# A change to a kernel

A Trainium2 kernel in raw Bass. Each change is traced through the code before it is run; then its result is given, and at the end why.

## The inputs

From the reference program:

~~~python
D_MODEL = 1024
BATCH = 1
SEQ = 512
DEPTH = 2
N_MEM = 256
N_EVEN = (DEPTH + 1) // 2
N_ODD = DEPTH // 2
ALPHA = (2.0 * DEPTH) ** 0.25
BETA = (8.0 * DEPTH) ** -0.25
LN_EPS = 1e-5
NEG = -1e30
POOL_WIDTH = D_MODEL // 2
POOL_WINDOWS = (2, 4, 8, 16)
POOL_GROUP = POOL_WIDTH // len(POOL_WINDOWS)
NSA_HEADS = 8
NSA_KV_HEADS = 2
NSA_HEAD_DIM = (D_MODEL // 2) // NSA_HEADS
NSA_GROUP = NSA_HEADS // NSA_KV_HEADS
CMP_BLOCK = 32
CMP_STRIDE = 16
SEL_BLOCK = 64
SEL_COUNT = 16
WINDOW = 512
Q_BLOCK = 128
N_BRANCH = 3
FORCE_SCORE = 1e4
ROPE_THETA = 500000.0
ROT_DIM = NSA_HEAD_DIM // 4
Q_WIDTH = NSA_HEADS * NSA_HEAD_DIM
KV_WIDTH = NSA_KV_HEADS * NSA_HEAD_DIM
GATE_WIDTH = NSA_HEADS * N_BRANCH
EVEN_SPLITS = (POOL_WIDTH, Q_WIDTH, GATE_WIDTH) + (KV_WIDTH,) * (2 * N_BRANCH)
EVEN_IN_WIDTH = sum(EVEN_SPLITS)
RNN_WIDTH = 1280
RNN_BLOCKS = 10
RNN_BLOCK_W = RNN_WIDTH // RNN_BLOCKS
CONV_WIDTH = 4
LRU_C = 8.0
X_HEADS = 4
X_HEAD_DIM = D_MODEL // X_HEADS
~~~

The reference program's inputs, by name, type and shape:

~~~text
x: float32 [1, 512, 1024]
mem: float32 [1, 256, 1024]
positions: int32 [1, 512]
e_w_in: float32 [1, 1024, 1816]
e_pool_w: float32 [1, 4, 128, 128]
e_pool_scale: float32 [1, 512]
e_cmp_pos_k: float32 [1, 32, 64]
e_cmp_pos_v: float32 [1, 32, 64]
e_cmp_wk: float32 [1, 2048, 64]
e_cmp_wv: float32 [1, 2048, 64]
e_w_out: float32 [1, 1024, 1024]
o_w_in: float32 [1, 1024, 2560]
o_conv_w: float32 [1, 4, 1280]
o_conv_b: float32 [1, 1280]
o_wa: float32 [1, 10, 128, 128]
o_ba: float32 [1, 1280]
o_wx: float32 [1, 10, 128, 128]
o_bx: float32 [1, 1280]
o_lambda: float32 [1, 1280]
o_w_out: float32 [1, 1280, 1024]
x_wq: float32 [2, 1024, 1024]
x_wkv: float32 [2, 1024, 2048]
x_wo: float32 [2, 1024, 1024]
f_w_up: float32 [2, 1024, 5632]
f_w_down: float32 [2, 2816, 1024]
ln_g: float32 [2, 3, 1024]
ln_b: float32 [2, 3, 1024]
~~~

## The kernel

This version passes the check below. Parts that the changes do not touch are left out, as marked.

~~~python
from contextlib import ExitStack
import numpy as np
import concourse.bass as bass
from concourse import mybir
F32 = mybir.dt.float32
F32R = mybir.dt.float32r
BF16 = mybir.dt.bfloat16
I32 = mybir.dt.int32
ALU = mybir.AluOpType
ACT = mybir.ActivationFunctionType
AX = mybir.AxisListType
P = 128
D = 1024
KT = D // P
SEQ = 512
TT = SEQ // P
MEM = 256
MT = MEM // P
DEPTH = 2
ALPHA = (2.0 * DEPTH) ** 0.25
EPS = 1e-5
NEG = -1e30
WINDOWS = (2, 4, 8, 16)
HEADS, KV_HEADS, HD = 8, 2, 64
GROUP = HEADS // KV_HEADS
GATES = HEADS * 3
CMP_BLOCK, CMP_STRIDE = 32, 16
NCMP = (SEQ - CMP_BLOCK) // CMP_STRIDE + 1
ROT = HD // 4
HALF = ROT // 2
RNN = 1280
RT = RNN // P
X_HEADS, X_HD = 4, D // 4
FFN = 2816
FT = FFN // P
PAD = 16
CONV = 4
COLS = 512
BANK = 512
RING = 4
C_ID = 0
C_CAUSAL = C_ID + P
C_PINV = C_CAUSAL + P
C_INVF = C_PINV + 4 * PAD
C_CMASK = C_INVF + HALF
C_ROWOK = C_CMASK + TT * 32
C_END = C_ROWOK + TT
V_POSK, V_POSV = 0, CMP_BLOCK
V_PSCALE = 2 * CMP_BLOCK
V_CONVW = V_PSCALE + 4
V_CONVB = V_CONVW + CONV * RT
V_BA = V_CONVB + RT
V_BX = V_BA + RT
V_LAM = V_BX + RT
V_END = V_LAM + RT
E_Q = 512
E_GATE = 1024
E_KV = E_GATE + GATES
E_KS = E_KV + 256
# ... lines 60 to 101 left out
PLAN = plan_groups()
INDEX = {name: i for i, (name, _, _, _) in enumerate(PLAN)}
CHUNK0 = {name: sum(k for _, k, _, _ in PLAN[:i]) for name, i in INDEX.items()}
ACT_BEFORE = {name: sum(a for _, _, a, _ in PLAN[:i]) for name, i in INDEX.items()}
DVE_BEFORE = {name: sum(v for _, _, _, v in PLAN[:i]) for name, i in INDEX.items()}
ACT_AFTER = {name: ACT_BEFORE[name] + PLAN[i][2] for name, i in INDEX.items()}
DVE_AFTER = {name: DVE_BEFORE[name] + PLAN[i][3] for name, i in INDEX.items()}
RG_SETS = [(6, 4, "oin0", 0), (2, 4, "oin1", 0), (0, 2, "oin2", 2)]
GATE_SETS = [(8, 2, "oin2"), (4, 4, "oin3"), (0, 4, "oin4")]
OIN_COL = [2048, 1536, 1024, 512, 0]
BRANCHES = ("sel", "win", "cmp")
UNITS = [(qb, g, b) for qb in range(TT) for g in range(KV_HEADS) for b in BRANCHES]
def unit_blocks(u):
    qb, _, b = UNITS[u]
    return 1 if b == "cmp" else qb + 1
PT_BEFORE = [sum(unit_blocks(v) for v in range(u)) for u in range(len(UNITS) + 1)]
def hybrid_trunk(nc, a, out):
    ctx = ExitStack()
    with ctx:
        def at(name, shape, dt, offset):
            return nc.alloc_sbuf_tensor_at(name, shape, dt, offset=offset)
        cur = [16512]
        def place(name, shape, dt):
            n = int(np.prod(shape[1:])) * mybir.dt.size(dt)
            o = cur[0]
            cur[0] += (n + 31) // 32 * 32
            return at(name, shape, dt, o), o
        x_res, _ = place("x_res", [P, TT, D], F32)
        fm_hi, _ = place("fm_hi", [P, KT, SEQ], F32R)
        fm_lo, _ = place("fm_lo", [P, KT, SEQ], F32R)
        w_raw, _ = place("w_raw", [P, RING, COLS], F32)
        w_hi, _ = place("w_hi", [P, RING, COLS], F32R)
        w_lo, _ = place("w_lo", [P, RING, COLS], F32R)
        k_mem, _ = place("k_mem", [P, KT, MEM], F32)
        v_mem, o_v = place("v_mem", [P, MT, D], F32)
        consts, _ = place("consts", [P, C_END], F32)
        chan, _ = place("chan", [P, V_END], F32)
        ident_b, _ = place("ident_b", [P, P], BF16)
        causal_b, _ = place("causal_b", [P, P], BF16)
        cmask_b, _ = place("cmask_b", [P, TT, 32], BF16)
        stats, _ = place("stats", [P, TT, 2, 6], F32)
        mv, _ = place("mv", [P, TT, 2], F32)
        lnc, _ = place("lnc", [P, 4, TT], F32)
        negmax, _ = place("negmax", [P, 2, 4], F32)
        rowsum, _ = place("rowsum", [P, 2, 4], F32)
        weight, _ = place("weight", [P, 2, 4], F32)
        gates, _ = place("gates", [P, TT, GATES], F32)
        kcT, _ = place("kcT", [P, KV_HEADS, NCMP], F32)
        vc_tok, _ = place("vc_tok", [NCMP, KV_HEADS * HD], F32)
        trig, _ = place("trig", [P, 2, TT + 1, HALF], F32)
        lru_c, _ = place("lru_c", [P, 2, RT], F32)
        ln_g, o_ln = place("ln_g", [P, D], F32)
        ln_b, _ = place("ln_b", [P, D], F32)
        cur[0] = o_ln + 10 * 2 * P * 4
        m0 = cur[0]
        mem_hi, _ = place("mem_hi", [P, KT, MEM], F32R)
        mem_lo, _ = place("mem_lo", [P, KT, MEM], F32R)
        G = cur[0]
# ... lines 160 to 194 left out
        R = m0
        x_pad = at("x_pad", [P, 4, CONV - 1 + SEQ], F32, R)
        xc = at("xc", [P, 4, SEQ], F32, R + 8256)
        ra = at("ra", [P, 4, SEQ], F32, R + 8256 + 8192)
# ... lines 199 to 208 left out
        ps = ctx.enter_context(nc.psum_tensor("ps", [P, 8, BANK], F32))
        def sem(name):
            return ctx.enter_context(nc.semaphore(name))
        w_landed = [sem(f"w_landed{i}") for i in range(RING)]
# ... lines 213 to 216 left out
        w_rounded, w_split, w_used = sem("w_rounded"), sem("w_split"), sem("w_used")
# ... lines 218 to 235 left out
        def chunk_sources():
            def rows(w, k, cols, n):
                return [(w[k * P:(k + 1) * P, cols:cols + n], 0, n)]
            for name, steps, _, _ in PLAN:
                for k in range(steps):
                    kind, n = name.split("_")[0], int(name.split("_")[1]) if "_" in name else 0
                    if name in ("ein0", "ein1"):
                        yield rows(a["e_w_in"][0], k, 512 * int(name[3]), 512)
                    elif name == "ein2":
                        yield rows(a["e_w_in"][0], k, E_KS, 512)
                    elif name == "ein3":
                        yield rows(a["e_w_in"][0], k, E_GATE, GATES + 256)
                    elif name[:4] == "eout":
# ... lines 249 to 257 left out
                    elif kind[0] == "q":
                        yield rows(a["x_wq"][int(kind[1])], k, 512 * n, 512)
                    elif kind[:2] == "wo":
                        yield rows(a["x_wo"][int(kind[2])], k, 512 * n, 512)
                    elif kind[:2] == "dn":
                        yield rows(a["f_w_down"][int(kind[2])], k, 512 * n, 512)
                    else:
# ... lines 265 to 268 left out
        CHUNKS = list(chunk_sources())
        LANDS = [0] * RING
        LANDED = []
        for c, pieces in enumerate(CHUNKS):
            LANDS[c % RING] += 16 * len(pieces)
            LANDED.append(LANDS[c % RING])
        WIDTH = [sum(n for _, _, n in pieces) for pieces in CHUNKS]
        TURNED = {}
        for name, steps, na, nd in PLAN:
            if steps == 0 and "attn" not in name:
                TURNED[name] = len(TURNED) + 1
        @block.sync
        def _(sp):
# ... lines 282 to 300 left out
            def weights(first, last):
                for c in range(first, last):
                    if c >= RING:
                        sp.wait_ge(w_split, c - RING + 1)
                    for src, o, n in CHUNKS[c]:
                        sp.dma_start(w_raw[:, c % RING, o:o + n], src).then_inc(w_landed[c % RING], 16)
            def ln_params(l, i):
                sp.dma_start(ln_g[:, :], a["ln_g"][l, i].partition_broadcast(P)).then_inc(s_lnp, 16)
                sp.dma_start(ln_b[:, :], a["ln_b"][l, i].partition_broadcast(P)).then_inc(s_lnp, 16)
            weights(0, CHUNK0["ein1"])
            for half in (0, 1):
                for n, name in enumerate(("e_cmp_wk", "e_cmp_wv")):
# ... lines 313 to 315 left out
            ln_params(0, 0)
            weights(CHUNK0["ein1"], CHUNK0["k0_0"])
            sp.wait_ge(evac_d, DVE_AFTER["to"])
            sp.dma_start(mem_tok[:, :, :], a["mem"][0].rearrange("(t p) d -> p t d", p=P)).then_inc(s_mem, 16)
            weights(CHUNK0["k0_0"], CHUNK0["q0_1"])
            sp.wait_ge(x_ready, TT * 1)
            ln_params(0, 1)
            weights(CHUNK0["q0_1"], CHUNK0["up0_1"])
            sp.wait_ge(x_ready, TT * 2)
            ln_params(0, 2)
            weights(CHUNK0["up0_1"], CHUNK0["oin1"])
            sp.wait_ge(x_ready, TT * 3)
            sp.dma_start(w_gates[:, 0, :, :], a["o_wa"][0].rearrange("h i j -> i h j")).then_inc(s_wgates, 16)
            sp.dma_start(w_gates[:, 1, :, :], a["o_wx"][0].rearrange("h i j -> i h j")).then_inc(s_wgates, 16)
            sp.dma_start(posb[:, :], a["positions"][0].partition_broadcast(P)).then_inc(s_posb, 16)
            weights(CHUNK0["oin1"], CHUNK0["oout0"])
            sp.wait_ge(filled, TURNED["ia2"])
            ln_params(1, 0)
            weights(CHUNK0["oout0"], CHUNK0["q1_1"])
            sp.wait_ge(x_ready, TT * 4)
            ln_params(1, 1)
            weights(CHUNK0["q1_1"], CHUNK0["up1_1"])
            sp.wait_ge(x_ready, TT * 5)
            ln_params(1, 2)
            weights(CHUNK0["up1_1"], len(CHUNKS))
            for t in range(TT):
                sp.wait_ge(x_ready, TT * 5 + t + 1)
                sp.dma_start(out[0, t * P:(t + 1) * P, :], x_res[:, t, :]).then_inc(s_out, 16)
            sp.wait_ge(s_out, 16 * TT)
        @block.gpsimd
        def _(pool):
            for c in range(len(CHUNKS)):
                s, n = c % RING, WIDTH[c]
                pool.wait_ge(w_landed[s], LANDED[c])
                if c >= RING:
                    pool.wait_ge(w_used, c - RING + 1)
                nc.gpsimd.tensor_copy(w_hi[:, s, :n], w_raw[:, s, :n]).then_inc(w_rounded, 1)
                pool.wait_ge(w_rounded, c + 1)
                nc.gpsimd.tensor_tensor(w_lo[:, s, :n], w_raw[:, s, :n], w_hi[:, s, :n].bitcast(F32),
                                        ALU.subtract).then_inc(w_split, 1)
        @block.tensor
        def _(pe):
            def begin(name):
                i = INDEX[name]
                if i >= 2:
                    before = PLAN[i - 2][0]
                    evacuated(before)
                return 4 * (i % 2)
            def evacuated(name):
                if ACT_AFTER[name]:
                    pe.wait_ge(evac_a, ACT_AFTER[name])
                if DVE_AFTER[name]:
                    pe.wait_ge(evac_d, DVE_AFTER[name])
            def passes(outp, k, steps, w, x, w_first):
                for n, (i, j) in enumerate(((0, 0), (0, 1), (1, 0))):
                    lhsT, rhs = (w[i], x[j]) if w_first else (x[j], w[i])
                    last = nc.tensor.matmul(outp, lhsT, rhs, start=(k == 0 and n == 0),
                                            stop=(k == steps - 1 and n == 2))
                return last
            def turn(out_, in_, n=P):
                return nc.tensor.transpose(out_, in_, ident[0:n, 0:n])
            def turn_tokens(name, tok, tiles):
                b0 = begin(name)
                for i, t in enumerate(tiles):
                    for k in range(KT):
                        last = turn(ps[:, b0 + 2 * i + k // 4, (k % 4) * P:(k % 4 + 1) * P], tok[:, t, k * P:(k + 1) * P])
                last.then_inc(filled, 1)
            fm = (fm_hi, fm_lo)
            mem = (mem_hi, mem_lo)
            def product(name, act, tokens, feature_major, col0=(0, P, 2 * P, 3 * P)):
                b0, steps = begin(name), PLAN[INDEX[name]][1]
                hi, lo = act
                for k in range(steps):
                    c = CHUNK0[name] + k
                    s, n = c % RING, WIDTH[c]
                    pe.wait_ge(w_split, c + 1)
                    nb = len(col0) if feature_major else tokens // P
                    for j in range(nb):
                        if feature_major:
                            w = [w_[:, s, col0[j]:col0[j] + P] for w_ in (w_hi, w_lo)]
                            last = passes(ps[:, b0 + j, :tokens], k, steps, w, (hi[:, k, :], lo[:, k, :]), True)
                        else:
                            x = [x_[:, k, j * P:(j + 1) * P] for x_ in (hi, lo)]
                            last = passes(ps[:, b0 + j, :n], k, steps, (w_hi[:, s, :n], w_lo[:, s, :n]), x, False)
                    last.then_inc(w_used, 1)
            pe.wait_ge(s_consts, 16)
            pe.wait_ge(s_x[0], 16)
# ... lines 403 to 406 left out
            turn_tokens("x1", x_res, (2, 3))
            b0 = begin("small")
            pe.wait_ge(s_rows, 16 * (5 + CONV + 4))
            turn(ps[:, b0, V_POSK:V_POSK + CMP_BLOCK], rows_posk[:, :, :].rearrange("l a d -> l (a d)"), CMP_BLOCK)
# ... lines 411 to 413 left out
            evacuated("x1")
            product("ein0", fm, SEQ, True)
            product("ein1", fm, SEQ, False)
            product("ein2", fm, SEQ, False)
            product("ein3", fm, SEQ, True, (0, GATES, GATES + P))
            b0 = begin("mix")
            pe.wait_ge(s_poolw, 16)
            pe.wait_ge(pooled_ready, 4)
            for g in range(4):
                last = nc.tensor.matmul(ps[:, b0 + g, :], pool_w[:, g, :], pool_in[:, g, PAD:], start=True, stop=True)
            last.then_inc(filled, 1)
            b0 = begin("tq")
            pe.wait_ge(q_ready, 1)
            for j in range(4):
                for t in range(TT):
                    last = turn(ps[:, b0 + j, t * P:(t + 1) * P], q_tok[:, t, j * P:(j + 1) * P])
            last.then_inc(filled, 1)
            b0 = begin("tk")
            pe.wait_ge(kdup_ready, 2)
            for b in (0, 1):
# ... lines 434 to 437 left out
            last.then_inc(filled, 1)
            b0 = begin("cmp")
            pe.wait_ge(rawpos_ready, 4)
            pe.wait_ge(s_cmpw, 64)
# ... lines 442 to 450 left out
            last.then_inc(filled, 1)
            b0 = begin("tkc")
            pe.wait_ge(kcdup_ready, 1)
            for g in range(KV_HEADS):
                last = turn(ps[:, b0 + g, 0:NCMP], kc_dup[:, g, :, :].rearrange("p a d -> p (a d)"), NCMP)
            last.then_inc(filled, 1)
            evacuated("tkc")
            pe.wait_ge(tables_ready, 3)
            def scores(u):
                qb, g, b = UNITS[u]
                if u:
                    pe.wait_ge(exped, u)
                n = NCMP if b == "cmp" else (qb + 1) * P
                for r in range(GROUP):
                    hh = g * GROUP + r
# ... lines 466 to 514 left out
            product("eout0", fm, SEQ, False)
            product("eout1", fm, SEQ, False)
            pe.wait_ge(s_mem, 16)
            turn_tokens("tm", mem_tok, (0, 1))
# ... lines 519 to 523 left out
            for l in range(DEPTH):
                if l:
                    def recurrence_gates(n):
                        first, tiles, _, _ = RG_SETS[n]
                        pe.wait_ge(s_wgates, 32)
                        pe.wait_ge(conv_ready, sum(s[1] for s in RG_SETS[:n + 1]))
                        for i, kind in enumerate(("ra", "ia")):
                            b0 = begin(f"{kind}{n}")
                            for j in range(tiles):
                                last = nc.tensor.matmul(ps[:, b0 + j, :], w_gates[:, i, first + j, :], xc[:, j, :],
                                                        start=True, stop=True)
                            last.then_inc(filled, 1)
                    product("oin0", fm, SEQ, True)
                    product("oin1", fm, SEQ, True)
                    recurrence_gates(0)
                    product("oin2", fm, SEQ, True)
                    recurrence_gates(1)
                    product("oin3", fm, SEQ, True)
# ... lines 542 to 544 left out
                    product("oout0", (y_hi, y_lo), SEQ, False)
                    product("oout1", (y_hi, y_lo), SEQ, False)
                def turn_normed(i):
                    for n in (0, 1):
                        pe.wait_ge(x_ready, TT * (3 * l + i) + 2 * n + 2)
                        turn_tokens(f"ln{l}{i}_{n}", x_res, (2 * n, 2 * n + 1))
                    evacuated(f"ln{l}{i}_1")
                turn_normed(0)
                product(f"q{l}_0", fm, SEQ, True)
                product(f"q{l}_1", fm, SEQ, True)
                evacuated(f"q{l}_1")
                def x_scores(u):
                    v = l * TT + u
                    if u >= 2:
                        pe.wait_ge(x_exped, v - 1)
                    for r in range(X_HEADS):
                        for k in (0, 1):
                            last = nc.tensor.matmul(ps[:, 2 * (u % 2) + r // 2, (r % 2) * MEM:(r % 2 + 1) * MEM],
                                                    q_x[:, 2 * r + k, u * P:(u + 1) * P], k_mem[:, 2 * r + k, :],
                                                    start=(k == 0), stop=(k == 1))
                    last.then_inc(x_scored, 1)
# ... lines 566 to 580 left out
                for n in (0, 1):
                    b0 = 4 * (INDEX[f"xo{l}_{n}"] % 2)
                    for j in range(4):
                        r = 2 * n + j // 2
# ... lines 585 to 588 left out
                    last.then_inc(filled, 1)
                evacuated(f"xo{l}_1")
                product(f"wo{l}_0", fm, SEQ, False)
                product(f"wo{l}_1", fm, SEQ, False)
                if l == 0:
                    product("k1_0", mem, MEM, True)
# ... lines 595 to 598 left out
                pe.wait_ge(g_ready, (l + 1) * FT)
                product(f"dn{l}_0", (g_hi, g_lo), SEQ, False)
                product(f"dn{l}_1", (g_hi, g_lo), SEQ, False)
                if l == 0:
                    product("v1_0", mem, MEM, False)
                    product("v1_1", mem, MEM, False)
                    turn_normed(2)
        def group_filled(eng, name):
            if PLAN[INDEX[name]][1]:
                eng.wait_ge(w_used, CHUNK0[name] + PLAN[INDEX[name]][1])
            else:
                eng.wait_ge(filled, TURNED[name])
        def bank(name, j):
            return ps[:, 4 * (INDEX[name] % 2) + j, :]
        def fm_target(tile_hi, name, j):
            t, k = 2 * int(name[-1] if name != "tm" else 0) + j // 2, 4 * (j % 2)
            return tile_hi[:, k:k + 4, t * P:(t + 1) * P]
        def quarter(p):
            return p.rearrange("p (k s) -> p k s", s=P)
        @block.scalar
        def _(act):
            chain = [0]
            def settle(ins):
                chain[0] += 1
                ins.then_inc(a_chain, 1)
                act.wait_ge(a_chain, chain[0])
            def turn_evac(name, hi):
                group_filled(act, name)
                for j in range(4):
                    nc.scalar.activation(fm_target(hi, name, j), quarter(bank(name, j)), ACT.Copy).then_inc(evac_a, 1)
            turn_evac("x0", fm_hi)
            turn_evac("x1", fm_hi)
            group_filled(act, "small")
            nc.scalar.activation(chan[:, :], bank("small", 0)[:, 0:V_END], ACT.Copy).then_inc(evac_a, 1)
            act.wait_ge(ang_ready, 1)
            nc.scalar.activation(trig[:, 1, :, :].rearrange("p t f -> p (t f)"), ang[:, 0, :], ACT.Sin).then_inc(trig_ready, 1)
            nc.scalar.activation(trig[:, 0, :, :].rearrange("p t f -> p (t f)"), ang[:, 1, :], ACT.Sin).then_inc(trig_ready, 1)
            act.wait_ge(sp_ready, 1)
            nc.scalar.activation(lru_c[:, 1, :], lru_c[:, 0, :], ACT.Exp).then_inc(sp_exp, 1)
            act.wait_ge(pads_ready, 1)
            group_filled(act, "ein0")
            for j in range(4):
                nc.scalar.activation(pool_in[:, j, PAD:], bank("ein0", j), ACT.Copy).then_inc(evac_a, 1)
            group_filled(act, "ein1")
            for j in range(4):
                nc.scalar.activation(q_tok[:, j, :], bank("ein1", j), ACT.Copy, scale=HD ** -0.5).then_inc(evac_a, 1)
            group_filled(act, "ein2")
            for j in range(4):
                nc.scalar.activation(kv_tok[:, j, :], bank("ein2", j), ACT.Copy).then_inc(evac_a, 1)
            group_filled(act, "ein3")
            nc.scalar.activation(gateT[:, :], bank("ein3", 0)[0:GATES, :], ACT.Sigmoid).then_inc(evac_a, 1)
            for n in (0, 1):
                nc.scalar.activation(raw_cmp[:, n, :], bank("ein3", 1 + n), ACT.Copy).then_inc(evac_a, 1)
            group_filled(act, "mix")
            for j in range(4):
                nc.scalar.activation(fm_hi[:, j, :], bank("mix", j), ACT.Copy,
                                     scale=chan[:, V_PSCALE + j:V_PSCALE + j + 1]).then_inc(evac_a, 1)
            group_filled(act, "tq")
            for j in range(4):
                nc.scalar.activation(qT[:, j, :], bank("tq", j), ACT.Copy).then_inc(evac_a, 1)
            group_filled(act, "tk")
            for j in range(4):
                nc.scalar.activation(kT[:, j // 2, j % 2, :], bank("tk", j), ACT.Copy).then_inc(evac_a, 1)
            group_filled(act, "cmp")
            b0 = 4 * (INDEX["cmp"] % 2)
            cmp_banks = ps[0:NCMP, b0:b0 + 2, :]
            nc.scalar.activation(kc_tok[:, :, :], cmp_banks[:, :, 0:HD], ACT.Copy).then_inc(evac_a, 1)
            nc.scalar.activation(vc_tok[:, :].rearrange("n (g d) -> n g d", d=HD), cmp_banks[:, :, HD:2 * HD], ACT.Copy).then_inc(evac_a, 1)
            nc.scalar.activation(gates[:, :, :].rearrange("p t c -> p (t c)"), bank("cmp", 2)[:, 0:TT * GATES], ACT.Copy).then_inc(evac_a, 1)
            group_filled(act, "tkc")
            for g in range(KV_HEADS):
                nc.scalar.activation(kcT[:, g, :], bank("tkc", g)[:, 0:NCMP], ACT.Copy).then_inc(evac_a, 1)
            def exps(u):
                qb, g, b = UNITS[u]
                n = NCMP if b == "cmp" else (qb + 1) * P
                act.wait_ge(maxed, u + 1)
                if u >= 2:
                    act.wait_ge(turned, PT_BEFORE[u - 1])
                for r in range(GROUP):
                    last = nc.scalar.activation(probs[:, u % 2, r, :n], ps[:, r, :n], ACT.Exp,
                                                bias=negmax[:, u % 2, r:r + 1], accum_out=rowsum[:, u % 2, r:r + 1])
                last.then_inc(exped, 1)
            exps(0)
            for u in range(len(UNITS)):
                if u + 1 < len(UNITS):
                    exps(u + 1)
                n = NCMP if UNITS[u][2] == "cmp" else P
                if u:
                    act.wait_ge(pv_done, u)
                for kb in range(unit_blocks(u)):
                    i = PT_BEFORE[u] + kb
                    if i % 2:
                        act.wait_ge(turned, i + 1)
                        nc.scalar.activation(probsT[0:n, kb, :], ps[0:n, 5, :], ACT.Copy).then_inc(pt_a, 1)
            group_filled(act, "to")
            for t in range(TT):
                nc.scalar.activation(fm_hi[:, 4:8, t * P:(t + 1) * P], quarter(bank("to", t)), ACT.Copy).then_inc(evac_a, 1)
            turn_evac("tm", mem_hi)
            def keys_evac(l):
                for n in (0, 1):
                    group_filled(act, f"k{l}_{n}")
                    for j in range(4):
                        nc.scalar.activation(k_mem[:, 4 * n + j, :], bank(f"k{l}_{n}", j)[:, :MEM], ACT.Copy).then_inc(evac_a, 1)
            def values_evac(l):
                for n in (0, 1):
                    group_filled(act, f"v{l}_{n}")
                    for m in range(MT):
                        nc.scalar.activation(v_mem[:, m, 512 * n:512 * (n + 1)], bank(f"v{l}_{n}", m), ACT.Copy).then_inc(evac_a, 1)
            def norm(l, i):
                v = 3 * l + i
                act.wait_ge(ln_var, v + 1)
                nc.scalar.activation(lnc[:, 1, :], lnc[:, 0, :], ACT.Sqrt).then_inc(ln_sd, 1)
                act.wait_ge(ln_coef, v + 1)
                for t in range(TT):
                    nc.scalar.activation(x_res[:, t, :], x_res[:, t, :], ACT.Identity, scale=lnc[:, 2, t:t + 1],
                                         bias=lnc[:, 3, t:t + 1]).then_inc(ln_norm, 1)
            def norm_turned(l, i):
                turn_evac(f"ln{l}{i}_0", fm_hi)
                turn_evac(f"ln{l}{i}_1", fm_hi)
            for l in range(DEPTH):
                if l:
                    gates_done = [0]
                    def gate_evac(n):
                        first, tiles, name = GATE_SETS[n]
                        if name != "oin2":
                            group_filled(act, name)
                        for j in range(tiles):
                            i = gates_done[0]
                            nc.scalar.activation(gg[:, :], bank(name, j), ACT.Gelu_apprx_tanh).then_inc(evac_a, 1)
                            act.wait_ge(gg_used, i + 1)
                            nc.scalar.activation(y_hi[:, first + j, :], h[:, first + j, :], ACT.Copy).then_inc(y_hi_ready, 1)
                            gates_done[0] += 1
                    def x_evac(n):
                        first, tiles, name, b = RG_SETS[n]
                        if n:
                            act.wait_ge(conv_ready, sum(s[1] for s in RG_SETS[:n]))
                        else:
                            act.wait_ge(pads_ready, 2)
                        group_filled(act, name)
                        for j in range(tiles):
                            nc.scalar.activation(x_pad[:, j, CONV - 1:], bank(name, b + j), ACT.Copy).then_inc(evac_a, 1)
                    def lru(n):
                        first, tiles, _, _ = RG_SETS[n]
                        done = sum(s[1] for s in RG_SETS[:n])
                        if n:
                            act.wait_ge(h_ready, done)
                        group_filled(act, f"ra{n}")
                        for j in range(tiles):
                            nc.scalar.activation(ra[:, j, :], bank(f"ra{n}", j), ACT.Sigmoid,
                                                 bias=chan[:, V_BA + first + j:V_BA + first + j + 1]).then_inc(evac_a, 1)
                        group_filled(act, f"ia{n}")
                        for j in range(tiles):
                            nc.scalar.activation(ib[:, j, :], bank(f"ia{n}", j), ACT.Sigmoid,
                                                 bias=chan[:, V_BX + first + j:V_BX + first + j + 1]).then_inc(evac_a, 1)
                        act.wait_ge(evac_a, ACT_AFTER[f"ra{n}"])
                        act.wait_ge(lru_ready, 1)
                        for j in range(tiles):
                            last = nc.scalar.activation(tm[:, j, :], ra[:, j, :], ACT.Tanh, scale=lru_c[:, 0, first + j:first + j + 1])
                        settle(last)
                        for j in range(tiles):
                            nc.scalar.activation(ra[:, j, :], ra[:, j, :], ACT.Exp,
                                                 scale=lru_c[:, 1, first + j:first + j + 1]).then_inc(ta_ready, 1)
                        for j in range(tiles):
                            act.wait_ge(m2_ready, done + j + 1)
                            nc.scalar.activation(tm[:, j, :], tm[:, j, :], ACT.Sqrt).then_inc(mult_ready, 1)
                    x_evac(0)
                    x_evac(1)
                    lru(0)
                    group_filled(act, "oin2")
                    gate_evac(0)
                    x_evac(2)
                    lru(1)
                    gate_evac(1)
                    lru(2)
                    gate_evac(2)
                norm(l, 0)
                if l == 0:
                    keys_evac(0)
                    values_evac(0)
                norm_turned(l, 0)
                for n in (0, 1):
                    group_filled(act, f"q{l}_{n}")
                    for j in range(4):
                        nc.scalar.activation(q_x[:, 4 * n + j, :], bank(f"q{l}_{n}", j), ACT.Copy, scale=X_HD ** -0.5).then_inc(evac_a, 1)
                def x_exps(u):
                    v = l * TT + u
                    act.wait_ge(x_maxed, v + 1)
                    if u >= 2:
                        act.wait_ge(x_turned, MT * (v - 1))
                    for r in range(X_HEADS):
                        c0 = (r % 2) * MEM
                        last = nc.scalar.activation(px[:, u % 2, r, :], ps[:, 2 * (u % 2) + r // 2, c0:c0 + MEM], ACT.Exp,
                                                    bias=negmax[:, u % 2, r:r + 1], accum_out=rowsum[:, u % 2, r:r + 1])
                    last.then_inc(x_exped, 1)
                x_exps(0)
                for u in range(TT):
                    if u + 1 < TT:
                        x_exps(u + 1)
                    act.wait_ge(x_turned, MT * (l * TT + u) + 2)
                    nc.scalar.activation(pxT[:, 1, :, u * P:(u + 1) * P], quarter(ps[:, 5, :]), ACT.Copy).then_inc(xpt_a, 1)
                for n in (0, 1):
                    group_filled(act, f"xo{l}_{n}")
                    for j in range(4):
                        nc.scalar.activation(fm_hi[:, 4 * n + j, :], bank(f"xo{l}_{n}", j), ACT.Copy).then_inc(evac_a, 1)
                norm(l, 1)
                if l == 0:
                    keys_evac(1)
                norm_turned(l, 1)
                for n in range(FT // 2):
                    name = f"up{l}_{n}"
                    group_filled(act, name)
                    for j in (0, 1):
                        if n:
                            act.wait_ge(evac_d, DVE_BEFORE[name] - 1 + j)
                        nc.scalar.activation(silu[:, j, :], bank(name, j), ACT.Silu).then_inc(evac_a, 1)
                    for j in (0, 1):
                        i = l * FT + 2 * n + j
                        act.wait_ge(evac_d, DVE_BEFORE[name] + j + 1)
                        nc.scalar.activation(g_hi[:, 2 * n + j, :], gf[:, j, :], ACT.Copy).then_inc(g_hi_ready, 1)
                norm(l, 2)
                if l == 0:
                    values_evac(1)
                    norm_turned(l, 2)
        @block.vector
        def _(dve):
            chain = [0]
            def settle(ins):
                chain[0] += 1
                ins.then_inc(d_chain, 1)
                dve.wait_ge(d_chain, chain[0])
            def low_part(lo, full, hi, done):
                nc.vector.tensor_tensor(lo, full, hi.bitcast(F32), ALU.subtract).then_inc(done, 1)
            def turn_evac(name, hi, lo):
                for j in range(4):
                    dve.wait_ge(evac_a, ACT_BEFORE[name] + j + 1)
                    low_part(fm_target(lo, name, j), quarter(bank(name, j)), fm_target(hi, name, j), evac_d)
# ... lines 835 to 857 left out
            edge = 3.1415925
            settle(nc.vector.tensor_scalar(ang[:, 0, :], ang[:, 0, :], edge, -edge, ALU.min, ALU.max))
            settle(nc.vector.scalar_tensor_tensor(out=ang[:, 1, :], in0=ang[:, 0, :], scalar=-1.0, in1=ang[:, 0, :],
                                                  op0=ALU.mult, op1=ALU.max))
            nc.vector.tensor_scalar(ang[:, 1, :], ang[:, 1, :], -1.0, np.pi / 2, ALU.mult, ALU.add).then_inc(ang_ready, 1)
            turn_evac("x0", fm_hi, fm_lo)
            turn_evac("x1", fm_hi, fm_lo)
            dve.wait_ge(evac_a, ACT_AFTER["small"])
            lam = chan[:, V_LAM:V_LAM + RT]
            settle(nc.vector.tensor_scalar(lru_c[:, 0, :], lam, -1.0, None, ALU.mult))
            nc.vector.tensor_tensor(lru_c[:, 0, :], lru_c[:, 0, :], lam, ALU.min).then_inc(sp_ready, 1)
            dve.wait_ge(sp_exp, 1)
            z, w = lru_c[:, 1, :], lru_c[:, 0, :]
# ... lines 871 to 879 left out
            settle(nc.vector.scalar_tensor_tensor(out=acc, in0=acc, scalar=2.0, in1=w, op0=ALU.mult, op1=ALU.mult))
            settle(nc.vector.tensor_scalar(z, lam, -1.0, 0.0, ALU.mult, ALU.max))
            settle(nc.vector.tensor_tensor(acc, acc, z, ALU.add))
            nc.vector.tensor_scalar(lru_c[:, 0, :], acc, 8.0, None, ALU.mult)
            nc.vector.tensor_scalar(lru_c[:, 1, :], acc, -8.0, None, ALU.mult).then_inc(lru_ready, 1)
            dve.wait_ge(lru_ready, 1)
            for g, win in enumerate(WINDOWS):
                dve.wait_ge(evac_a, ACT_BEFORE["ein0"] + g + 1)
                src, sh, n = pool_in[:, g, :], 1, 0
                while sh < win:
# ... lines 890 to 899 left out
            def rotate(x1, x2, cos, sin, tmp, done=None):
                t0, t1, t2 = tmp
                nc.vector.tensor_tensor(t0, x1, sin, ALU.mult)
                nc.vector.tensor_tensor(t1, x2, sin, ALU.mult)
                settle(nc.vector.tensor_tensor(t2, x1, cos, ALU.mult))
                settle(nc.vector.tensor_tensor(x2, x2, cos, ALU.mult))
                nc.vector.tensor_tensor(x1, t2, t1, ALU.subtract)
                last = nc.vector.tensor_tensor(x2, x2, t0, ALU.add)
                if done is None:
                    settle(last)
                else:
                    last.then_inc(done, 1)
            dve.wait_ge(trig_ready, 2)
            dve.wait_ge(evac_a, ACT_AFTER["ein1"])
            for t in range(TT):
                qh = q_tok[:, t, :].rearrange("p (h d) -> p h d", d=HD)
                tmp = [rot_tmp[:, i, t * 64:(t + 1) * 64].rearrange("p (h d) -> p h d", d=HALF) for i in range(3)]
                cs = [trig[:, i, t, :].unsqueeze(1).to_broadcast([P, HEADS, HALF]) for i in (0, 1)]
                rotate(qh[:, :, 0:HALF], qh[:, :, HALF:ROT], cs[0], cs[1], tmp, None if t < TT - 1 else q_ready)
            dve.wait_ge(evac_a, ACT_AFTER["ein2"])
            for b in (0, 1):
                for t in range(TT):
# ... lines 922 to 930 left out
            for n in (0, 1):
                dve.wait_ge(evac_a, ACT_BEFORE["ein3"] + 2 + n)
                for part in (0, 1):
                    c0 = (V_POSK, V_POSV)[n] + part * CMP_STRIDE
# ... lines 935 to 938 left out
            for j in range(4):
                dve.wait_ge(evac_a, ACT_BEFORE["mix"] + j + 1)
                nc.vector.scalar_tensor_tensor(out=fm_lo[:, j, :], in0=bank("mix", j), scalar=chan[:, V_PSCALE + j:V_PSCALE + j + 1],
                                               in1=fm_hi[:, j, :].bitcast(F32), op0=ALU.mult, op1=ALU.subtract).then_inc(evac_d, 1)
            dve.wait_ge(evac_a, ACT_BEFORE["cmp"] + 1)
            kc = kc_tok[:, :, :]
            tmp = [rot_tmp[0:NCMP, i, 128:144].rearrange("p (g d) -> p g d", d=HALF) for i in range(3)]
# ... lines 946 to 949 left out
            def row_max(u):
                qb, _, b = UNITS[u]
                n = NCMP if b == "cmp" else (qb + 1) * P
                dve.wait_ge(scored, u + 1)
                if u >= 2:
                    dve.wait_ge(exped, u - 1)
                nc.vector.tensor_reduce(negmax[:, u % 2, :], ps[:, 0:4, :n], AX.X, ALU.max, negate=True).then_inc(maxed, 1)
            dve.wait_ge(evac_a, ACT_AFTER["cmp"])
            added = [0]
            row_max(0)
# ... lines 960 to 992 left out
            for t in range(TT):
                dve.wait_ge(evac_a, ACT_BEFORE["to"] + t + 1)
                low_part(fm_lo[:, 4:8, t * P:(t + 1) * P], quarter(bank("to", t)), fm_hi[:, 4:8, t * P:(t + 1) * P], evac_d)
            def residual(names):
                for n, name in enumerate(names):
                    group_filled(dve, name)
                    for t in range(TT):
                        xs = x_res[:, t, 512 * n:512 * (n + 1)]
                        nc.vector.scalar_tensor_tensor(out=xs, in0=xs, scalar=ALPHA, in1=bank(name, t), op0=ALU.mult,
                                                       op1=ALU.add).then_inc(evac_d, 1)
            def norm(l, i, names):
                v = 3 * l + i
                for t in range(TT):
                    for n in (0, 1):
                        dve.wait_ge(evac_d, DVE_BEFORE[names[n]] + t + 1)
                        last = nc.vector.bn_stats(stats[:, t, n, :], x_res[:, t, 512 * n:512 * (n + 1)])
                settle(last)
                for t in range(TT):
                    last = nc.vector.bn_aggr(mv[:, t, :], stats[:, t, :, :].rearrange("p a b -> p (a b)"))
                settle(last)
                nc.vector.tensor_scalar(lnc[:, 0, :], mv[:, :, 1], EPS, None, ALU.add).then_inc(ln_var, 1)
                dve.wait_ge(ln_sd, v + 1)
                settle(nc.vector.reciprocal(lnc[:, 2, :], lnc[:, 1, :]))
                nc.vector.scalar_tensor_tensor(out=lnc[:, 3, :], in0=mv[:, :, 0], scalar=-1.0, in1=lnc[:, 2, :],
                                               op0=ALU.mult, op1=ALU.mult).then_inc(ln_coef, 1)
                dve.wait_ge(s_lnp, 32 * (v + 1))
                for t in range(TT):
                    dve.wait_ge(ln_norm, TT * v + t + 1)
                    settle(nc.vector.tensor_tensor(x_res[:, t, :], x_res[:, t, :], ln_g[:, :], ALU.mult))
                    nc.vector.tensor_tensor(x_res[:, t, :], x_res[:, t, :], ln_b[:, :], ALU.add).then_inc(x_ready, 1)
                if (l, i) != (DEPTH - 1, 2):
                    turn_evac(f"ln{l}{i}_0", fm_hi, fm_lo)
                    turn_evac(f"ln{l}{i}_1", fm_hi, fm_lo)
            for l in range(DEPTH):
# ... lines 1027 to 1030 left out
                if l:
# ... lines 1032 to 1048 left out
                    def lru(n):
                        first, tiles, _, _ = RG_SETS[n]
                        done = sum(s[1] for s in RG_SETS[:n])
                        dve.wait_ge(evac_a, ACT_AFTER[f"ia{n}"])
                        for j in range(tiles):
                            dve.wait_ge(ta_ready, done + j + 1)
                            settle(nc.vector.tensor_tensor(ra[:, j, :], ra[:, j, :], keep[:, :], ALU.mult))
                            settle(nc.vector.tensor_tensor(gg[:, :], ra[:, j, :], ra[:, j, :], ALU.mult))
                            nc.vector.tensor_tensor(ib[:, j, :], ib[:, j, :], xc[:, j, :], ALU.mult)
                            settle(nc.vector.scalar_tensor_tensor(out=tm[:, j, :], in0=keep[:, :], scalar=0.0, in1=tm[:, j, :],
                                                                  op0=ALU.is_equal, op1=ALU.max))
                            nc.vector.scalar_tensor_tensor(out=tm[:, j, :], in0=gg[:, :], scalar=1.0, in1=tm[:, j, :],
                                                           op0=ALU.add, op1=ALU.mult).then_inc(m2_ready, 1)
                            dve.wait_ge(m2_ready, done + j + 1)
                        for j in range(tiles):
                            dve.wait_ge(mult_ready, done + j + 1)
                            settle(nc.vector.tensor_tensor(ib[:, j, :], ib[:, j, :], tm[:, j, :], ALU.mult))
                            nc.vector.tensor_tensor_scan(h[:, first + j, :], ra[:, j, :], ib[:, j, :], 0.0,
                                                         ALU.mult, ALU.add).then_inc(h_ready, 1)
                        dve.wait_ge(h_ready, done + tiles)
                    gates_done = [0]
                    def outputs(n):
                        first, tiles, name = GATE_SETS[n]
                        for j in range(tiles):
                            i = gates_done[0]
                            dve.wait_ge(evac_a, ACT_BEFORE[name] + j + 1)
                            hj = h[:, first + j, :]
                            nc.vector.tensor_tensor(hj, hj, gg[:, :], ALU.mult).then_inc(gg_used, 1)
                            dve.wait_ge(y_hi_ready, i + 1)
                            low_part(y_lo[:, first + j, :], hj, y_hi[:, first + j, :], y_ready)
                            gates_done[0] += 1
# ... lines 1080 to 1090 left out
                def x_max(u):
                    dve.wait_ge(x_scored, l * TT + u + 1)
                    s = ps[:, 2 * (u % 2):2 * (u % 2) + 2, :].rearrange("p b (h m) -> p (b h) m", m=MEM)
                    nc.vector.tensor_reduce(negmax[:, u % 2, :], s, AX.X, ALU.max, negate=True).then_inc(x_maxed, 1)
                x_max(0)
                for u in range(TT):
# ... lines 1097 to 1131 left out
INPUTS = ["x", "mem", "positions", "e_w_in", "e_pool_w", "e_pool_scale", "e_cmp_pos_k", "e_cmp_pos_v", "e_cmp_wk",
          "e_cmp_wv", "e_w_out", "o_w_in", "o_conv_w", "o_conv_b", "o_wa", "o_ba", "o_wx", "o_bx", "o_lambda",
          "o_w_out", "x_wq", "x_wkv", "x_wo", "f_w_up", "f_w_down", "ln_g", "ln_b"]
def kernel(**inputs):
# ... lines 1136 to 1139 left out
    for name in INPUTS + ["consts"]:
        v = shape_constants() if name == "consts" else np.ascontiguousarray(inputs[name])
        arrays[f"in_{name}"] = v
        aps[name] = nc.dram_tensor(f"in_{name}", v.shape, mybir.dt.from_np(v.dtype), kind="ExternalInput").ap()
    out = nc.dram_tensor("out_x", (1, SEQ, D), F32, kind="ExternalOutput").ap()
# ... lines 1145 to 1148 left out
~~~

## The check

Each version is built for the chip and then run in the instruction-level simulator with its race detector on. The run must end, and the outputs must be finite and agree with the reference within bounds. A version can fail by a data race, a semaphore race, a deadlock, NaN or inf, wrong values, a read of memory that it has not written, or a refusal by the build. The simulator fills memory that was never written with NaN and refuses most reads of bytes that still belong to an earlier tile.

## Change 1, to the kernel above

~~~diff
--- before.py
+++ after.py
@@ -346,10 +346,6 @@
         def _(pool):
             for c in range(len(CHUNKS)):
                 s, n = c % RING, WIDTH[c]
-                pool.wait_ge(w_landed[s], LANDED[c])
-                if c >= RING:
-                    pool.wait_ge(w_used, c - RING + 1)
-                nc.gpsimd.tensor_copy(w_hi[:, s, :n], w_raw[:, s, :n]).then_inc(w_rounded, 1)
                 pool.wait_ge(w_rounded, c + 1)
                 nc.gpsimd.tensor_tensor(w_lo[:, s, :n], w_raw[:, s, :n], w_hi[:, s, :n].bitcast(F32),
                                         ALU.subtract).then_inc(w_split, 1)
@@ -622,13 +618,25 @@
                 chain[0] += 1
                 ins.then_inc(a_chain, 1)
                 act.wait_ge(a_chain, chain[0])
+            rounded = [0]
+            def round_weights(last):
+                for c in range(rounded[0], min(last, len(CHUNKS))):
+                    s, n = c % RING, WIDTH[c]
+                    act.wait_ge(w_landed[s], LANDED[c])
+                    if c >= RING:
+                        act.wait_ge(w_used, c - RING + 1)
+                    nc.scalar.activation(w_hi[:, s, :n], w_raw[:, s, :n], ACT.Copy).then_inc(w_rounded, 1)
+                rounded[0] = max(rounded[0], last)
+            def filled_by(name):
+                round_weights(CHUNK0[name] + PLAN[INDEX[name]][1] + RING - 1)
+                group_filled(act, name)
             def turn_evac(name, hi):
-                group_filled(act, name)
+                filled_by(name)
                 for j in range(4):
                     nc.scalar.activation(fm_target(hi, name, j), quarter(bank(name, j)), ACT.Copy).then_inc(evac_a, 1)
             turn_evac("x0", fm_hi)
             turn_evac("x1", fm_hi)
-            group_filled(act, "small")
+            filled_by("small")
             nc.scalar.activation(chan[:, :], bank("small", 0)[:, 0:V_END], ACT.Copy).then_inc(evac_a, 1)
             act.wait_ge(ang_ready, 1)
             nc.scalar.activation(trig[:, 1, :, :].rearrange("p t f -> p (t f)"), ang[:, 0, :], ACT.Sin).then_inc(trig_ready, 1)
@@ -636,36 +644,36 @@
             act.wait_ge(sp_ready, 1)
             nc.scalar.activation(lru_c[:, 1, :], lru_c[:, 0, :], ACT.Exp).then_inc(sp_exp, 1)
             act.wait_ge(pads_ready, 1)
-            group_filled(act, "ein0")
+            filled_by("ein0")
             for j in range(4):
                 nc.scalar.activation(pool_in[:, j, PAD:], bank("ein0", j), ACT.Copy).then_inc(evac_a, 1)
-            group_filled(act, "ein1")
+            filled_by("ein1")
             for j in range(4):
                 nc.scalar.activation(q_tok[:, j, :], bank("ein1", j), ACT.Copy, scale=HD ** -0.5).then_inc(evac_a, 1)
-            group_filled(act, "ein2")
+            filled_by("ein2")
             for j in range(4):
                 nc.scalar.activation(kv_tok[:, j, :], bank("ein2", j), ACT.Copy).then_inc(evac_a, 1)
-            group_filled(act, "ein3")
+            filled_by("ein3")
             nc.scalar.activation(gateT[:, :], bank("ein3", 0)[0:GATES, :], ACT.Sigmoid).then_inc(evac_a, 1)
             for n in (0, 1):
                 nc.scalar.activation(raw_cmp[:, n, :], bank("ein3", 1 + n), ACT.Copy).then_inc(evac_a, 1)
-            group_filled(act, "mix")
+            filled_by("mix")
             for j in range(4):
                 nc.scalar.activation(fm_hi[:, j, :], bank("mix", j), ACT.Copy,
                                      scale=chan[:, V_PSCALE + j:V_PSCALE + j + 1]).then_inc(evac_a, 1)
-            group_filled(act, "tq")
+            filled_by("tq")
             for j in range(4):
                 nc.scalar.activation(qT[:, j, :], bank("tq", j), ACT.Copy).then_inc(evac_a, 1)
-            group_filled(act, "tk")
+            filled_by("tk")
             for j in range(4):
                 nc.scalar.activation(kT[:, j // 2, j % 2, :], bank("tk", j), ACT.Copy).then_inc(evac_a, 1)
-            group_filled(act, "cmp")
+            filled_by("cmp")
             b0 = 4 * (INDEX["cmp"] % 2)
             cmp_banks = ps[0:NCMP, b0:b0 + 2, :]
             nc.scalar.activation(kc_tok[:, :, :], cmp_banks[:, :, 0:HD], ACT.Copy).then_inc(evac_a, 1)
             nc.scalar.activation(vc_tok[:, :].rearrange("n (g d) -> n g d", d=HD), cmp_banks[:, :, HD:2 * HD], ACT.Copy).then_inc(evac_a, 1)
             nc.scalar.activation(gates[:, :, :].rearrange("p t c -> p (t c)"), bank("cmp", 2)[:, 0:TT * GATES], ACT.Copy).then_inc(evac_a, 1)
-            group_filled(act, "tkc")
+            filled_by("tkc")
             for g in range(KV_HEADS):
                 nc.scalar.activation(kcT[:, g, :], bank("tkc", g)[:, 0:NCMP], ACT.Copy).then_inc(evac_a, 1)
             def exps(u):
@@ -690,26 +698,34 @@
                     if i % 2:
                         act.wait_ge(turned, i + 1)
                         nc.scalar.activation(probsT[0:n, kb, :], ps[0:n, 5, :], ACT.Copy).then_inc(pt_a, 1)
-            group_filled(act, "to")
+            filled_by("to")
             for t in range(TT):
                 nc.scalar.activation(fm_hi[:, 4:8, t * P:(t + 1) * P], quarter(bank("to", t)), ACT.Copy).then_inc(evac_a, 1)
             turn_evac("tm", mem_hi)
             def keys_evac(l):
                 for n in (0, 1):
-                    group_filled(act, f"k{l}_{n}")
+                    filled_by(f"k{l}_{n}")
                     for j in range(4):
                         nc.scalar.activation(k_mem[:, 4 * n + j, :], bank(f"k{l}_{n}", j)[:, :MEM], ACT.Copy).then_inc(evac_a, 1)
             def values_evac(l):
                 for n in (0, 1):
-                    group_filled(act, f"v{l}_{n}")
+                    filled_by(f"v{l}_{n}")
                     for m in range(MT):
                         nc.scalar.activation(v_mem[:, m, 512 * n:512 * (n + 1)], bank(f"v{l}_{n}", m), ACT.Copy).then_inc(evac_a, 1)
-            def norm(l, i):
+            def norm(l, i, spread):
                 v = 3 * l + i
+                last = (("eout1", "oout1")[l], f"wo{l}_1", f"dn{l}_1")[i]
+                round_weights(CHUNK0[last] + PLAN[INDEX[last]][1] + RING - 1)
+                if spread:
+                    round_weights(rounded[0] + 5)
                 act.wait_ge(ln_var, v + 1)
                 nc.scalar.activation(lnc[:, 1, :], lnc[:, 0, :], ACT.Sqrt).then_inc(ln_sd, 1)
+                if spread:
+                    round_weights(rounded[0] + 1)
                 act.wait_ge(ln_coef, v + 1)
                 for t in range(TT):
+                    if spread and t:
+                        round_weights(rounded[0] + 1)
                     nc.scalar.activation(x_res[:, t, :], x_res[:, t, :], ACT.Identity, scale=lnc[:, 2, t:t + 1],
                                          bias=lnc[:, 3, t:t + 1]).then_inc(ln_norm, 1)
             def norm_turned(l, i):
@@ -721,7 +737,7 @@
                     def gate_evac(n):
                         first, tiles, name = GATE_SETS[n]
                         if name != "oin2":
-                            group_filled(act, name)
+                            filled_by(name)
                         for j in range(tiles):
                             i = gates_done[0]
                             nc.scalar.activation(gg[:, :], bank(name, j), ACT.Gelu_apprx_tanh).then_inc(evac_a, 1)
@@ -734,7 +750,7 @@
                             act.wait_ge(conv_ready, sum(s[1] for s in RG_SETS[:n]))
                         else:
                             act.wait_ge(pads_ready, 2)
-                        group_filled(act, name)
+                        filled_by(name)
                         for j in range(tiles):
                             nc.scalar.activation(x_pad[:, j, CONV - 1:], bank(name, b + j), ACT.Copy).then_inc(evac_a, 1)
                     def lru(n):
@@ -742,11 +758,11 @@
                         done = sum(s[1] for s in RG_SETS[:n])
                         if n:
                             act.wait_ge(h_ready, done)
-                        group_filled(act, f"ra{n}")
+                        filled_by(f"ra{n}")
                         for j in range(tiles):
                             nc.scalar.activation(ra[:, j, :], bank(f"ra{n}", j), ACT.Sigmoid,
                                                  bias=chan[:, V_BA + first + j:V_BA + first + j + 1]).then_inc(evac_a, 1)
-                        group_filled(act, f"ia{n}")
+                        filled_by(f"ia{n}")
                         for j in range(tiles):
                             nc.scalar.activation(ib[:, j, :], bank(f"ia{n}", j), ACT.Sigmoid,
                                                  bias=chan[:, V_BX + first + j:V_BX + first + j + 1]).then_inc(evac_a, 1)
@@ -764,20 +780,20 @@
                     x_evac(0)
                     x_evac(1)
                     lru(0)
-                    group_filled(act, "oin2")
+                    filled_by("oin2")
                     gate_evac(0)
                     x_evac(2)
                     lru(1)
                     gate_evac(1)
                     lru(2)
                     gate_evac(2)
-                norm(l, 0)
+                norm(l, 0, l == 0)
                 if l == 0:
                     keys_evac(0)
                     values_evac(0)
                 norm_turned(l, 0)
                 for n in (0, 1):
-                    group_filled(act, f"q{l}_{n}")
+                    filled_by(f"q{l}_{n}")
                     for j in range(4):
                         nc.scalar.activation(q_x[:, 4 * n + j, :], bank(f"q{l}_{n}", j), ACT.Copy, scale=X_HD ** -0.5).then_inc(evac_a, 1)
                 def x_exps(u):
@@ -797,16 +813,16 @@
                     act.wait_ge(x_turned, MT * (l * TT + u) + 2)
                     nc.scalar.activation(pxT[:, 1, :, u * P:(u + 1) * P], quarter(ps[:, 5, :]), ACT.Copy).then_inc(xpt_a, 1)
                 for n in (0, 1):
-                    group_filled(act, f"xo{l}_{n}")
+                    filled_by(f"xo{l}_{n}")
                     for j in range(4):
                         nc.scalar.activation(fm_hi[:, 4 * n + j, :], bank(f"xo{l}_{n}", j), ACT.Copy).then_inc(evac_a, 1)
-                norm(l, 1)
+                norm(l, 1, l == 0)
                 if l == 0:
                     keys_evac(1)
                 norm_turned(l, 1)
                 for n in range(FT // 2):
                     name = f"up{l}_{n}"
-                    group_filled(act, name)
+                    filled_by(name)
                     for j in (0, 1):
                         if n:
                             act.wait_ge(evac_d, DVE_BEFORE[name] - 1 + j)
@@ -815,7 +831,7 @@
                         i = l * FT + 2 * n + j
                         act.wait_ge(evac_d, DVE_BEFORE[name] + j + 1)
                         nc.scalar.activation(g_hi[:, 2 * n + j, :], gf[:, j, :], ACT.Copy).then_inc(g_hi_ready, 1)
-                norm(l, 2)
+                norm(l, 2, l == 0)
                 if l == 0:
                     values_evac(1)
                     norm_turned(l, 2)
~~~

### Trace

1. Hunks in diff order.
 - Pool loop: loses the `w_landed` wait, the `w_used` wait and the `tensor_copy` into `w_hi`; keeps `wait_ge(w_rounded, c + 1)` and the subtract into `w_lo`, which increments `w_split`.
 - ScalarE: gains `round_weights` (waits `w_landed`, `w_used`; reads `w_raw`, writes `w_hi`, increments `w_rounded`) and `filled_by`. `turn_evac` and `small` use it.
 - `ein0` to `tkc`: `filled_by`.
 - `to`, keys and values: `filled_by`. `norm` gains `spread`, up to 5+1+3 = 9 extra chunks.
 - Recurrence, queries, `xo`, `up`: `filled_by`. `norm(l, i, l == 0)` at three calls.

2. Operand legality. The new op is `activation(w_hi[:, s, :n], w_raw[:, s, :n], ACT.Copy)`: SBUF to SBUF, F32 in, F32R out, equal shapes, n = `WIDTH[c]`. The same function already writes F32R in `fm_hi` and `g_hi`. `w_lo` is still `w_raw - w_hi`, so hi plus lo keeps representing the weight whatever the rounding. No buffer or name is new, so SBUF space is unchanged.

3. Does any slot lose its guard? For c = 0 to 3 there is no reuse. At c = 4, slot 0: ScalarE waits for `w_used` ≥ 1, so TensorE has finished chunk 0 before `w_hi` is rewritten. Pool writes `w_lo` slot 0 only after `w_rounded` ≥ 5, which the chunk 4 activation increments on completion, itself after both waits. The `w_lo` overwrite and the `w_raw` read are thus ordered through ScalarE. The Trainium skill's PSUM page says that an increment attached to an engine instruction fires on its completion. TensorE waits `w_split` ≥ c+1, which follows both writes.

4. Can the load of c+4 overwrite `w_raw` while ScalarE reads it? SP waits `w_split` ≥ c+1; that subtract followed `w_rounded` ≥ c+1, so both readers are finished. The next `w_landed[s]` increments also cannot start before ScalarE's wait for `LANDED[c]` has been met. `w_rounded` has one in-order producer and may run ahead of Pool harmlessly. No data or semaphore race is seen here.

5. Can ordinary `filled_by` wait for its own future? Let E be the end chunk of the group. The last c is E+2, and its wait is `w_used` ≥ E-1. Only the named group is needed, minus its last chunk. For `ein0`, E = 8: c goes 3..10, the final wait is 7. For `x0`, `x1` and `small`, E = 0: c = 0..2 and no `w_used` wait. Chunk 3 then waits for `ein0`; SP blocks at c = 7 on `w_split` ≥ 4. The printed loads between this block and `ein1` are compression weights and `ln_params(0, 0)`, not needed for `ein0`; the earlier loads lie in omitted lines, before the first `weights` call. For `ein0`, TensorE needs `evacuated("x1")` and `begin`, both already served by ScalarE and by VectorE's low parts.

6. Do the preloads cross an SP stall? `ein3` ends at 32; c reaches 34, in `eout0`, which is inside `weights(CHUNK0["ein1"], CHUNK0["k0_0"])`. `tm` has E = start of `k0_0`; its three extra chunks need `DVE_AFTER["to"]`, whose ScalarE evacuation is already issued. `v0_1` reaches into `q0_0`, still before SP's stall on `x_ready`. `q0_0` reaches `q0_1`, after the normalisation that satisfies `TT * 1`. `k1_1` reaches `up0_0`; `v1_1` reaches `oin0`; both precede the corresponding stalls. `oin0` reaches `oin1` only after `x_ready` = 12.

7. The stall `filled >= TURNED["ia2"]` precedes `oout0` loads. Could ScalarE ask for `oout0` first? Its order is `gate_evac(1)` (oin3), `lru(2)`, `gate_evac(2)` (oin4), and the cumulative `evac_a` counts follow plan order. Thus `ra2` and `ia2` ask only for the first three `oin4` chunks. `filled_by("oin4")` is the first to ask for `oout0`, after ScalarE has met `ia2`. The TensorE calls in this stretch are partly omitted; the printed evacuation order fixes the dependency.

8. Spread at `norm(0, 0)`: E ends `eout1`. The first call makes rounded = E+3; +5 gives c up to E+7, waiting `w_used` ≥ E+4. This goes beyond the completed group: is it circular? The next product chunks are `k0_0`, eight of them, E..E+7. `begin("k0_0")` needs `eout1` evacuated, done by VectorE's residual before its norm. `tm` has been evacuated by ScalarE before `norm`; VectorE's low part of it must precede its norm, or the turned `ln00` groups could never follow `tm`. Nothing in `k0_0` needs `x_ready` or `k_mem` evacuation.

9. The further calls: after Sqrt, c = E+8 waits E+5; before t = 1, 2, 3, c = E+9, E+10, E+11 wait E+6, E+7, E+8. E+8 is exactly all of `k0_0`. Chunk E+7 was rounded earlier, so it can be split and used. Chunks E+8..E+11 belong to `k0_1`, loaded before SP waits for `x_ready`. `v0_0`, which would need `k0_0` evacuated by the later `keys_evac`, is never waited for. The cycle does not form.

10. `norm(0, 1)`: E ends `wo0_1`; `k1_0` is called before the omitted lines and uses `mem`. Its `begin` needs `wo0_0`, evacuated by residual. SP reached through `up0_0` after `x_ready` = 4. `norm(0, 2)`: E ends `dn0_1`, then `v1_0` and `v1_1` precede `turn_normed(2)`; `begin("v1_0")` needs `dn0_0`, again VectorE's residual. E+8 is all of `v1_0`. SP's range reaches `oin1`. Both close.

11. Residual groups have no ScalarE evacuation, so who rounds them? Without `round_weights(CHUNK0[last] + ...)` before `wait_ge(ln_var, v + 1)`, ScalarE would hang. The line is present: `dn0_0` and `dn0_1` are fully rounded first. `g_ready` needs only `g_hi_ready`, already issued. `oout1` follows the last `y_hi`. `min(last, len(CHUNKS))` bounds the end; later calls round nothing.

12. Middle trips: `up0_n` needs `up0_(n-2)` evacuated through `begin`; ScalarE has issued its silu and `g_hi`, so VectorE can finish. Rounding for `oin2` needs `ra0` evacuated, done in `lru(0)`; `oin3` needs `ra1`, done in `lru(1)`; `oin4` needs `ra2`, done in `lru(2)`. `gg_used`, `m2_ready` and `conv_ready` waits do not need an unrounded chunk. Attention consumes no chunks.

13. No fault follows from the printed lines. The riskiest new access is the rounding of E+11 inside `norm(0, 0)`; its wait stops at `w_used` = E+8, which `product` can supply for all of `k0_0` without the unfinished normalisation. The overwrite of `w_lo` closes through ScalarE's `act.wait_ge(w_used, c - RING + 1)` followed by Pool's `pool.wait_ge(w_rounded, c + 1)`. The forecast is a pass, with residual risk in omitted plan and load lines.

Verdict before the run: it passes the check (chance of passing: 88 in 100).

### Result

The version passed the check.

## Why change 1 passed

A near version deadlocked:

~~~text
DeadlockException: Deadlock detected!
simulate(): machine quiescent with 65 timeline(s) still parked — deadlock:
  core 0 I-10882: parked on SemWait { wait: SyncWait { sync_type: semaphore, id: 151, ant_name: Some("ln_var"), wait_mode: sem_ge_imm, wait_value: Some(2), wait_reg: None }, receive_overhead_ns: 8 }
  core 0 I-13230: parked on SemWait { wait: SyncWait { sync_type: semaphore, id: 120, ant_name: Some("w_used"), wait_mode: sem_ge_imm, wait_value: Some(112), wait_reg: None }, receive_overhead_ns: 7 }
[cut]
~~~

From that version to this one:

~~~diff
--- before.py
+++ after.py
@@ -715,4 +715,6 @@
             def norm(l, i, spread):
                 v = 3 * l + i
+                last = (("eout1", "oout1")[l], f"wo{l}_1", f"dn{l}_1")[i]
+                round_weights(CHUNK0[last] + PLAN[INDEX[last]][1] + RING - 1)
                 if spread:
                     round_weights(rounded[0] + 5)
~~~

The change could most easily have broken in `norm`. ScalarE now rounds every weight chunk, but the `wo` groups are evacuated by VectorE's `residual`, so no `filled_by` names them. The line that keeps it right is `round_weights(CHUNK0[last] + PLAN[INDEX[last]][1] + RING - 1)`, placed before `act.wait_ge(ln_var, v + 1)`.

The near version lacks it. With 8 chunks per product, the products up to `q0_1` take 96 chunks, and `wo0_0` and `wo0_1` take 96 to 111. After `xo0_1` ScalarE has asked for 96 + 3 = 99. The spread adds 5, so chunks up to 103 are rounded, which is only `wo0_0`. ScalarE then parks on `ln_var` >= 2, that is v = 1.

The other printed wait, `w_used` >= 112, is the end of `wo0_1`. It is likely VectorE's `group_filled` in `residual`, since ScalarE is already parked. VectorE cannot reach the norm that increments `ln_var`, and ScalarE would round chunk 104 only after that wait. With the line, `last` is `wo0_1` and its call takes rounding to 112 + 3, and the spread 5 further, before the wait. The deciding rule comes from the code: an in-order engine must issue, before its wait, all of its own work that the wait depends on. The original kernel was protected because Pool rounded all chunks in its own loop.

On a chip. No chip run of this version is shown, and a pass in the simulator leaves that open.

The trace in hindsight. The forecast was right. Step 11 decided it: it asked who rounds the residual groups, named the added line and predicted a hang without it, which the near run shows for `wo0_1`. Steps 8 to 10 recount correctly: the last spread chunk E+11 waits for `w_used` = E+8, the whole next product. The pass settles for the simulator the doubts about SP's stalls and plan order. Among the stretches resting on left-out lines were the early SP loads in step 5, the recurrence order in steps 7 and 12, the place of VectorE's `tm` low part and of TensorE's `k0_0` in step 8, and the plan's order of groups behind each `begin` in steps 8 and 10; the call of `k1_0` itself is printed.

To carry over. When a weight-preparation loop moves from its own engine onto an engine that also evacuates results, check before each of that engine's waits that every chunk the awaited result depends on has already been issued, above all for groups another engine evacuates. Check also that reading ahead never waits on a group that needs the engine's own later work.
